# A change to a kernel

A Trainium2 kernel in raw Bass. Each change is traced through the code before it is run; then its result is given, and at the end why.

## The inputs

From the reference program:

~~~python
D_MODEL = 1024
BATCH = 1
SEQ = 256
DEPTH = 1
M_HEADS = 4
M_HEAD_DIM = 128
M_WIDTH = M_HEADS * M_HEAD_DIM
M_CONV = 4
M_CHUNK = 64
A_HEADS = 8
A_HEAD_DIM = 64
A_WIDTH = A_HEADS * A_HEAD_DIM
MOBA_BLOCK = 256
MOBA_TOPK = 3
Q_BLOCK = 64
ROPE_THETA = 10000.0
D_FF = ((8 * D_MODEL + 3 * 256 - 1) // (3 * 256)) * 256
N_MOD = 6
IN_SPLITS = (M_WIDTH, M_WIDTH, M_WIDTH, M_WIDTH, M_HEADS, M_HEADS, A_WIDTH, A_WIDTH, A_WIDTH, D_MODEL, D_MODEL)
D_IN = 4 * M_WIDTH + 2 * M_HEADS + 3 * A_WIDTH + 2 * D_MODEL
F_GATE_OFFSET = 4 * M_WIDTH + M_HEADS
RMS_EPS = 1e-6
POOL_WINDOWS = (2, 4, 8, 16)
N_POOL_GROUPS = len(POOL_WINDOWS)
POOL_GROUP_DIM = D_MODEL // 8
POOL_WIDTH = N_POOL_GROUPS * POOL_GROUP_DIM
SSD_WIDTH = D_MODEL
SSD_HEAD_DIM = 64
SSD_HEADS = SSD_WIDTH // SSD_HEAD_DIM
SSD_GROUPS = 2
HEADS_PER_GROUP = SSD_HEADS // SSD_GROUPS
SSD_STATE = 128
SSD_CONV = 4
SSD_CHUNK = 128
CONV_DIM = SSD_WIDTH + 2 * SSD_GROUPS * SSD_STATE
PEER_HEADS = 8
D_KEY = 256
def setup_inputs(seed=0):
    out = dict(first_inputs(seed))
    for name, value in second_inputs(seed + 1).items():
        if name != "x":
            out[name + "_2"] = value
    return out
def setup_inputs(seed=0):
    import zlib
    import numpy as np
    out = dict(_drawn_inputs(seed))
    spreads = {}
    factors = {'ada_b': 2.704,
     'norm1_g': 8.0,
     'norm2_g': 7.099,
     'conv_b': 64.0,
     'm_norm_g': 8.0,
     'norm_mix_2': 6.003,
     'norm_ffn_2': 22.064,
     'pool_b_2': 8.0,
     'pool_scale_2': 3.61,
     'conv_b_2': 21.836,
     'd_skip_2': 200.0,
     'ssd_norm_2': 36.118,
     'norm_final_2': 25.711}
    for name, (base, spread) in spreads.items():
        noise = np.random.default_rng([zlib.crc32(name.encode()), seed]).standard_normal(out[name].shape)
        drawn = base * np.exp(spread * noise) if base else spread * noise
        out[name] = jnp.asarray(drawn.astype(out[name].dtype))
    for name, factor in factors.items():
        out[name] = (out[name] * factor).astype(out[name].dtype)
    return out
~~~

## The kernel

This version passes the check below. Parts that the changes do not touch are left out, as marked.

~~~python
from contextlib import ExitStack, contextmanager
import concourse.bass as bass
from concourse import mybir
F32 = mybir.dt.float32
F32R = mybir.dt.float32r
I32 = mybir.dt.int32
U32 = mybir.dt.uint32
ALU = mybir.AluOpType
ACT = mybir.ActivationFunctionType
AX = mybir.AxisListType
P = 128
T = 256
NT = T // P
D = 1024
KC = D // P
MH, MD = 4, 128
# ... lines 17 to 20 left out
SH, SP = 16, 64
# ... lines 22 to 27 left out
QH, NK, TOPK = 8, 128, 16
# ... lines 29 to 33 left out
MAGIC = 12582912.0
TWO_PI = (6.28125, 0.0019350051879882812, 3.0199157663446432e-07)
PI_BELOW = 3.1415925
Z_MO, Z_GA, Z_GB, Z_N = 8, 12, 20, 28
TOK_BLOCKS = 4
COLS = {}
for _name, _width in (
    ("ada_b", 48), ("norm1", 8), ("norm2", 8), ("normf", 8), ("b_feat", Z_N), ("conv_w", 32), ("conv_b", 8),
    ("m_norm", 4), ("ada_b2", 48), ("norm_mix", 8), ("norm_ffn", 8), ("norm_final", 8), ("pool_b", 4),
    ("pool_scale", 4), ("conv_w2", 48), ("conv_b2", 12), ("d_skip", 8), ("ssd_norm", 8), ("b_i", 1), ("b_f", 1),
    ("dt_bias", 1), ("a_log", 1), ("inv_freq", 32),
# ... lines 45 to 59 stand in the diff
DVE_LOWERS = 128
DVE_FIRST = 61
# ... lines 62 to 71 left out
A_AT, D_AT = starts(RING_A), starts(RING_D)
BESIDE_Z = {8: ("qkT", 0), 9: ("qkT", 2), 10: ("qkT", 4), 11: ("qkT", 6), 17: ("probsT", 0), 18: ("probsT", 2),
# ... lines 74 to 91 left out
def repeat(eng, times, per):
    before = {c: c.n for c in per}
    with eng.Fori(0, times) as i:
        for c, k in per.items():
            c.loop = i * k
        yield i
    for c, k in per.items():
        assert c.n - before[c] == k, (c.n - before[c], k)
        c.loop, c.n = None, before[c] + k * times
class Own:
    def __init__(self, eng, sem):
        self.eng, self.sem, self.count = eng, sem, Count()
# ... lines 104 to 110 left out
    def bank(self):
        n = self.count.n
        self.count.n += 1
        assert n >= BANKS or self.count.loop is None
        if n >= BANKS:
            self.pe.wait_ge(self.drained, self.count.value(BANKS))
        return self.psum[:, n % BANKS, :]
    def full(self, ins):
        ins.then_inc(self.ready, 1)
# ... lines 120 to 122 left out
    def bank(self):
        n = self.count.n
        self.count.n += 1
        self.eng.wait_ge(self.ready, self.count.value())
        return self.psum[:, n % BANKS, :]
    def free(self, ins, settle=False):
        ins.then_inc(self.drained, 1)
        if settle:
            self.eng.wait_ge(self.drained, self.count.value())
def two_mixers_program(nc, x, c, c_2, pos, cols_in, bias_tok, pool_w, keys, ada, ada2, gates, tok, feat, proj,
                       wout, gateup, down, dt, win2, wout2, query, expert_down, expert_up, out):
    with ExitStack() as ctx:
# ... lines 135 to 137 left out
        def sem(name):
            if name not in sems:
                sems[name] = ctx.enter_context(nc.semaphore(name))
            return sems[name]
# ... lines 142 to 146 left out
        def at_place(name, at, n, dt=F32):
            return nc.alloc_sbuf_tensor_at(name, [P, n], dt, offset=map_at + 4 * at)
        RAW, HI, LO, X_AT, M_AT, H_AT, ARENA = 0, 4096, 6144, 8192, 10240, 12288, 16384
# ... lines 150 to 152 left out
        xT = at_place("xT", X_AT, KC * T)[:, :].rearrange("p (k t) -> p k t", t=T)
        mT = at_place("mT", M_AT, KC * T)[:, :].rearrange("p (k t) -> p k t", t=T)
        spare = at_place("spare", M_AT, 2048)
        h_hi = at_place("h_hi", H_AT, KC * T, F32R)[:, :].rearrange("p (k t) -> p k t", t=T)
        h_lo = at_place("h_lo", H_AT + KC * T, KC * T, F32R)[:, :].rearrange("p (k t) -> p k t", t=T)
        arena = at_place("arena", ARENA, 32768)
        ident = sb("ident", [P, P])
        ones = sb("ones", [P, P])
# ... lines 161 to 163 left out
        mods = sb("mods", [P, 2, 48])
        scale_cols = sb("scale_cols", [P, 2, KC])
        eps = sb("eps", [P, 1])
        late = sb("late", [P, 2304])
        taken = [0]
        def part(tensor, at, *shape):
            n = 1
            for s in shape:
                n *= s
            v = tensor[:, at:at + n]
            names = "abcd"[:len(shape)]
            if len(shape) > 1:
                v = v.rearrange(f"p ({' '.join(names)}) -> p {' '.join(names)}",
                                **{k: s for k, s in zip(names[1:], shape[1:])})
            return v
        def temp(*shape):
            at = taken[0]
            n = 1
            for s in shape:
                n *= s
            taken[0] += n
# ... lines 185 to 193 stand in the diff
        v_ext = temp(NT, MH, MD + 1)
        xn = temp(KC, T)
# ... lines 196 to 199 left out
        trig = temp(4, NT, 32)
# ... lines 201 to 204 left out
        def split_in(name, at, n):
            return [at_place(name + k, ARENA + at + i * n * T, n * T, F32R)[:, :].rearrange("p (k t) -> p k t", t=T)
                    for i, k in enumerate(("_hi", "_lo"))]
        yaT = part(arena, TOKS_AT, 4, T)
# ... lines 209 to 215 stand in the diff
        f_hi, f_lo = [at_place(n, ARENA + at, FC * T, F32R)[:, :].rearrange("p (k t) -> p k t", t=T)
                      for n, at in (("f_hi", F_AT + FC * T), ("f_lo", TOKS_AT + 2048 + 1024 + 1032 + 2048))]
        assert F_AT + 2 * FC * T <= TOKS_AT + 2048 + 1024 + 1032
        after = ADA_SLOTS * D + 2 * D
# ... lines 220 to 247 left out
        mix_hi, mix_lo = split_in("mix", ADA_SLOTS * D + 4096, MIXC)
        picks_r = at_place("picks_r", ARENA + DECAY_AT, SH, F32R)[:, :]
# ... lines 250 to 256 stand in the diff
        def row(i):
            return late[:, i * T:(i + 1) * T]
        r_i, r_f, r_abs, r_e, r_u, r_t, r_l, r_s = [row(i) for i in range(8)]
# ... lines 260 to 272 left out
        posf = part(small, 200, 2)
        rinv = sb("rinv", [P, T])
        rms = sb("rms", [P, T])
        inv_diag = rms[:, :].rearrange("p (t n) -> p t n", t=NT)
        x_diag = rinv[:, :].rearrange("p (t n) -> p t n", t=NT)
        pos_i = sb("pos_i", [P, NT], I32)
# ... lines 279 to 295 left out
        GROUPS = 2
# ... lines 297 to 299 left out
        def col(name, j=0, n=1, parts=P):
            a, w = COLS[name]
            assert j + n <= w
            return cols[0:parts, a + j:a + j + n]
# ... lines 304 to 306 left out
        ada_full = [sem(f"ada_full{s}") for s in range(ADA_SLOTS)]
        hi_ready, lo_ready, half_used, ada_used = sem("hi_ready"), sem("lo_ready"), sem("half_used"), sem("ada_used")
        a_ready, a_drained = sem("a_ready"), sem("a_drained")
        d_ready, d_drained = sem("d_ready"), sem("d_drained")
# ... lines 311 to 318 stand in the diff
                units.n += 1
                if n >= SLOTS:
                    v = 2 * (n - SLOTS) + 2
                    sp.wait_ge(lo_ready, v if units.loop is None else units.loop * 2 + v)
                sp.dma_start(raw[:, n % SLOTS * 1024:(n % SLOTS + 1) * 1024], src).then_inc(raw_full[n % SLOTS], 16)
            def load_ada(src):
                n = adas.n
                adas.n += 1
                if n >= ADA_SLOTS:
                    sp.wait_ge(ada_used, adas.value(ADA_SLOTS))
                sp.dma_start(ada_ring[:, n % ADA_SLOTS, :], src).then_inc(ada_full[n % ADA_SLOTS], 16)
            def stream(src, n, beside=None):
                turns, rest = divmod(n, 4)
                with repeat(sp, turns, {units: 4, adas: 4} if beside else {units: 4}) as i:
                    for j in range(4):
                        load(src(i * 4 + j))
                        if beside:
# ... lines 336 to 360 stand in the diff
                    load(gateup[i * 8 + (j + 4)])
# ... lines 362 to 387 left out
        def _(pool):
# ... lines 389 to 409 left out
            for first, n in ((0, DVE_FIRST), (DVE_LAST, UNITS - DVE_LOWERS - DVE_LAST)):
                halves.n = 2 * first
                if first:
                    pool.wait_ge(lo_ready, halves.n)
# ... lines 414 to 417 left out
        def _(act):
            A = Empty(act, psA, a_ready, a_drained)
            own = Own(act, sem("act_own"))
# ... lines 421 to 426 stand in the diff
                next_stage.n += 1
            next_stage.n = 0
            def split_half():
                n = halves.n
                halves.n += 1
                if n >= SLOTS:
                    act.wait_ge(half_used, halves.value(SLOTS) + next_stage.n)
# ... lines 434 to 438 left out
            def split(n_units=1):
                for _ in range(2 * n_units):
                    split_half()
# ... lines 442 to 446 left out
            def roots_of(name):
# ... lines 448 to 450 left out
                if name == "ssq_both":
# ... lines 452 to 454 left out
                    nc.scalar.activation(roots[:, 1, :], sums[:, 1, :], ACT.Sqrt,
                                         bias=eps_both).then_inc(sem("roots"), 1)
                else:
                    nc.scalar.activation(roots[:, 0, :], b[:, 0:NT], ACT.Sqrt,
                                         bias=eps[:, 0:1]).then_inc(sem("roots"), 1)
            def norm_modulated(name, sq, shifts, ready):
                squares(xT[:, :, :], sq, ready)
                roots_of(name)
                for j in range(KC):
                    norm_modulated.n += 1
                    act.wait_ge(sem("xn_ready"), norm_modulated.n)
# ... lines 466 to 502 stand in the diff
                    nc.scalar.activation(convT[:, j, :], convT[:, j, :], ACT.Silu,
                                         bias=col("conv_b", j)).then_inc(sem("m_qk"), 1)
            def softmax_exp(first):
                act.wait_ge(sem("nmx"), first // 4 + 1)
                for h in range(first, first + 2):
                    for t in range(NT):
                        p = probs[:, h, 0:P] if t == 0 else probs[:, h, P:3 * P]
                        k = h * NT + t
                        nc.scalar.activation(p, p, ACT.Exp, bias=nmx[:, k:k + 1], scale=AD ** -0.5,
                                             accum_out=sums[:, k:k + 1]).then_inc(sem("exps"), 1)
            def m_decay_exp(first):
                for h in range(first, first + 2):
                    act.wait_ge(sem("m_args"), h + 1)
                    for t in range(NT):
                        a = mw[:, h, 0:T] if t == 0 else mw[:, h, T:3 * P]
                        nc.scalar.activation(a, a, ACT.Exp, bias=m_cols[:, 0, h, t:t + 1]).then_inc(sem("m_w"), 1)
            def z_sigmoid(a, b):
                act.wait_ge(a_drained, MIXER_BANKS["z", b - 1] + 1)
                nc.scalar.activation(zT[:, a:b, :], zT[:, a:b, :], ACT.Sigmoid).then_inc(sem("sig_ready"), 1)
            def m_root():
                act.wait_ge(sem("m_ms"), 1)
                nc.scalar.activation(m_stat[:, 3, :], m_stat[:, 2, :], ACT.Sqrt, bias=eps[:, 0:1],
# ... lines 525 to 531 stand in the diff
            for u in range(8, Z_N):
                split_half()
                A.free(nc.scalar.activation(zT[:, u, :], A.bank()[:, 0:T], ACT.Identity,
                                            bias=col("b_feat", u)))
                if u in BESIDE_Z:
                    step, first = BESIDE_Z[u]
# ... lines 538 to 707 left out
        def _(dve):
# ... lines 709 to 717 left out
            def ada_block(which, j):
                n = ada_n.n
                ada_n.n += 1
                s = n % ADA_SLOTS
                at = 16 * (n // ADA_SLOTS + 1)
                dve.wait_ge(ada_full[s], at if ada_n.loop is None else ada_n.loop * 4 + at)
                V.scalar_tensor_tensor(out=ada_ring[:, s, :], in0=ada_ring[:, s, :], scalar=1.0,
                                       in1=c_row[:, which, :], op0=ALU.mult, op1=ALU.mult,
                                       accum_out=mods[:, which, bass.ds(j, 1)]).then_inc(ada_used, 1)
# ... lines 727 to 735 left out
            def ada_bias(which, lo, hi, bias, blocks):
                dve.wait_ge(ada_used, blocks)
                own(V.tensor_tensor(mods[:, which, lo * KC:hi * KC], mods[:, which, lo * KC:hi * KC],
                                    col(bias, lo * KC, (hi - lo) * KC), ALU.add))
            def gains(which, k, vec, name):
                own(V.scalar_tensor_tensor(out=scale_cols[:, k, :], in0=mods[:, which, vec * KC:(vec + 1) * KC],
                                           scalar=1.0, in1=col(name, 0, KC), op0=ALU.add, op1=ALU.mult))
# ... lines 743 to 748 left out
            def inverse_root(name):
                which = 1 if name == "ssq_both" else 0
                norms.n += 1
                dve.wait_ge(sem("roots"), norms.n)
                diagonal(inv_diag, roots[:, which, :], inverses[:, which, :], "inv_diag")
                dve.wait_ge(sem("inv_rows"), norms.n)
                return psA[:, A_AT[name] % BANKS, T:2 * T]
            def scaled(dst, src, gain, inverse, signal, first=0):
                for j in range(KC):
                    V.scalar_tensor_tensor(out=dst[:, j, :], in0=src[:, j, :], scalar=gain[:, j:j + 1],
                                           in1=inverse, op0=ALU.mult, op1=ALU.mult).then_inc(sem(signal), 1)
# ... lines 760 to 766 stand in the diff
                                               in1=inverse, op0=ALU.mult,
                                               op1=ALU.mult).then_inc(sem("xn_ready"), 1)
                    if j >= 1:
                        norm_modulated.n += 1
                        dve.wait_ge(sem("h_hi"), norm_modulated.n)
                        V.scalar_tensor_tensor(out=h_lo[:, j - 1, :], in0=xn_[:, j - 1, :],
                                               scalar=shift[:, j - 1:j], in1=h_hi[:, j - 1, :].bitcast(F32),
                                               op0=ALU.add, op1=ALU.subtract).then_inc(sem("h_lo"), 1)
                dve.sem_inc(a_drained, 1)
# ... lines 776 to 791 stand in the diff
            Dr.free(V.tensor_scalar(r_f[0:MH, :], b[32:32 + MH, 0:T], col("b_f", parts=MH), None, ALU.add),
                    settle=True)
            def log1p_exp(k, n, beside=None):
# ... lines 795 to 797 left out
                V.tensor_scalar(r_u[0:n, :], r_e[0:n, :], 1.0, None, ALU.add).then_inc(sem("row_u"), 1)
# ... lines 799 to 803 left out
                own(V.reciprocal(r_abs[0:n, :], r_u[0:n, :]))
# ... lines 805 to 865 stand in the diff
                for k in range(2):
# ... lines 867 to 870 left out
                for back in range(CONV):
                    for k in range(2):
# ... lines 873 to 875 left out
                        else:
                            dve.wait_ge(own.sem, own.count.value(1 if back < CONV - 1 else 1 - k))
                            ins = V.scalar_tensor_tensor(out=dst[:, j + k, back:T], in0=banks[k][:, 0:T - back],
                                                         scalar=tap, in1=dst[:, j + k, back:T],
                                                         op0=ALU.mult, op1=ALU.add)
                        if back < CONV - 1:
                            ins.then_inc(own.sem, 1)
# ... lines 883 to 905 stand in the diff
            for h in range(MH):
                b = Dr.bank()
# ... lines 908 to 913 stand in the diff
                for t in range(NT):
# ... lines 915 to 953 left out
            for j in range(KC):
                Dr.free(V.tensor_tensor(mT[:, j, :], Dr.bank()[:, 0:T], zT[:, Z_GA + j, :], ALU.mult))
                Dr.free(V.tensor_tensor(xn[:, j, :], Dr.bank()[:, 0:T], zT[:, Z_GB + j, :], ALU.mult), settle=True)
# ... lines 957 to 962 stand in the diff
            def residual(j, bank, gate_col):
                return V.scalar_tensor_tensor(out=xT[:, j, :], in0=bank, scalar=gate_col[:, j:j + 1],
                                              in1=xT[:, j, :], op0=ALU.mult, op1=ALU.add)
            def residual_all(gate_col):
                for k in range(BANKS):
                    b = Dr.bank()
# ... lines 969 to 978 stand in the diff
                    lower_weights()
# ... lines 980 to 984 left out
            V.tensor_scalar(both[:, 1, :], both[:, 1, :], EPS, None, ALU.add).then_inc(sem("both_w"), 1)
# ... lines 986 to 988 left out
            def up_chunk(j, behind=True):
                b = Dr.bank()
                dve.wait_ge(a_drained, j + (A_AT["gate"] + 1))
# ... lines 992 to 997 stand in the diff
                    ada_block(1, j - 2)
# ... lines 999 to 1003 left out
            V.tensor_tensor(picks_r, ident[:, 0:SH], ident[:, LOW_ROWS:LOW_ROWS + SH],
                            ALU.add).then_inc(sem("decay_consts"), 1)
# ... lines 1006 to 1239 left out
        def _(pe):
# ... lines 1241 to 1254 left out
            def stage_ends():
                pe.drain().then_inc(half_used, 1)
            def product(o, w, m, start, stop, opens=False):
                first = mm(o, w[0], m[0], start=start, stop=False, skip_group_check=True)
                if opens:
                    begun(first)
                mm(o, w[0], m[1], start=False, stop=False, skip_group_check=True)
                return mm(o, w[1], m[0], start=False, stop=stop, skip_group_check=True)
# ... lines 1263 to 1289 left out
            def unit(R, rhs, ready=None, beside=None):
                b = R.bank()
                for h in range(2):
                    done = half_blocks(b, half(), rhs, 4 * h, h == 1, ready)
                    if h == 1:
                        R.full(done)
                    if beside:
                        beside(h)
# ... lines 1298 to 1325 left out
            def row_blocks(n, rhs, ready, behind_first=None):
# ... lines 1327 to 1337 left out
                for j in range(rest):
                    one(turns * 4 + 1 + j)
# ... lines 1340 to 1359 stand in the diff
                b = Dr.bank()
                for k, src in ((0, r_i), (1, r_e)):
                    for t in range(NT):
                        at = (k * NT + t) * MH
                        last = nc.tensor.transpose(b[:, at:at + MH], src[0:MH, t * P:(t + 1) * P],
# ... lines 1365 to 1371 stand in the diff
                    last = nc.tensor.transpose(b[:, t * P:(t + 1) * P],
                                               toks[:, t, z * 512 + pr * P:z * 512 + (pr + 1) * P], ident[:, :])
                A.full(last)
            def attn_scores(h):
                pe.wait_ge(a_drained, MIXER_BANKS["qkT", 2 * (h // 2) + 1] + 1)
# ... lines 1377 to 1382 left out
                pe.wait_ge(sem("neg_m"), 1)
# ... lines 1384 to 1397 left out
            def attn_out(pr):
                b = A.bank()
                for z in range(2):
                    h = 2 * pr + z
                    pe.wait_ge(a_drained, MIXER_BANKS["probsT", h] + 1)
# ... lines 1403 to 1405 left out
                    last = mm(o[:, P:T], v_tok[:, 1, h * AD:(h + 1) * AD], probsT[:, h, T:3 * P],
                              start=False, stop=True, skip_group_check=True)
# ... lines 1408 to 1413 stand in the diff
                Dr.full(mm(b[:, MD + 1:2 * (MD + 1)], mw[:, h, T:3 * P], v_ext[:, 1, h, :], start=False, stop=True))
# ... lines 1415 to 1446 left out
            columns(A, 44, h_parts, Dr, ready=lambda k: (sem("h_lo"), KC + k + 1))
# ... lines 1448 to 1450 left out
            unit(Dr, h_parts, lambda k: (sem("h_lo"), 2 * KC + k + 1))
# ... lines 1452 to 1532 left out
                unit(A, h_parts, (lambda k: (sem("h_lo"), 3 * KC + k + 1)) if j == 0 else None)
# ... lines 1534 to 1594 left out
def kernel(**inputs):
# ... lines 1596 to 1610 left out
    w_in, b_in = a["w_in"][0], a["b_in"][0]
# ... lines 1612 to 1618 stand in the diff
    win2 = np.concatenate([w_in2[:, 1536:3072], w_in2[:, 512:1536], w_in2[:, 0:512]], axis=1)
    down = a["expert_down_2"][0].reshape(P, P, KC, P)
    down = np.ascontiguousarray(down.transpose(1, 3, 2, 0)).reshape(P, P, D)
# ... lines 1622 to 1639 left out
    arrays = {
        "x": np.ascontiguousarray(a["x"][0].T.reshape(KC, P, T).transpose(1, 0, 2)),
# ... lines 1642 to 1648 stand in the diff
        "keys": np.ascontiguousarray(keys.reshape(16, NK, P).transpose(2, 0, 1)),
# ... lines 1650 to 1671 left out
~~~

## The check

Each version is built for the chip and then run in the instruction-level simulator with its race detector on. The run must end, and the outputs must be finite and agree with the reference within bounds. A version can fail by a data race, a semaphore race, a deadlock, NaN or inf, wrong values, a read of memory that it has not written, or a refusal by the build. The simulator fills memory that was never written with NaN and refuses most reads of bytes that still belong to an earlier tile.

## Change 1, to the kernel above

~~~diff
--- before.py
+++ after.py
@@ -45,15 +45,15 @@
 ):
     COLS[_name] = (sum(w for _, w in COLS.values()), _width)
 NCOLS = sum(w for _, w in COLS.values())
-STREAM = (("gates", 1), ("tok", 16), ("feat", 28), ("proj", 8), ("wout", 8), ("gateup", 44), ("down", 22),
+STREAM = (("tok", 16), ("gates", 1), ("feat", 28), ("proj", 8), ("wout", 8), ("gateup", 44), ("down", 22),
           ("dt", 1), ("win2", 24), ("wout2", 12), ("query", 16), ("expert_down", 128), ("expert_up", 128))
 UNITS = sum(n for _, n in STREAM)
 SLOTS = 4
 HALF = 512
-RING_A = (("ssq1", 1), ("mixers", 40), ("ssq2", 1), ("gate", 22),
+RING_A = (("ssq1", 1), ("tok_v", 4), ("mixers", 40), ("ssq2", 1), ("gate", 22),
           ("ssq_both", 1), ("win2_z", 8), ("ssd_decay", 20), ("x_scale", 1), ("ssq_ssd", 1), ("ssq_ffn", 1), ("query", 16),
           ("experts", 128), ("ssq_final", 1))
-RING_D = (("gates", 1), ("tok", 8), ("qk", 8), ("gate_cols", 1), ("attn_scores", 8), ("m_decay", 4), ("m_scores", 4),
+RING_D = (("tok_qk", 4), ("gates", 1), ("qk", 8), ("gate_cols", 1), ("attn_scores", 8), ("m_decay", 4), ("m_scores", 4),
           ("m_out", 4), ("ymT", 4), ("proj", 16), ("wout", 8), ("up", 22), ("down", 4), ("dt", 1), ("xbc", 12), ("dt_cols", 1),
           ("xs_tok", 4), ("cb", 2), ("ssd", 8), ("pool", 4), ("wout2", 4), ("scores", 16), ("picksT", 3))
 BANKS = 4
@@ -185,9 +185,13 @@
             assert taken[0] <= 32768, taken[0]
             return part(arena, at, *shape)
         ADA_SLOTS = 4
+        LOW_ROWS = 32
         ada_ring = temp(ADA_SLOTS, D)
         c_row = temp(2, D)
-        b_tok = temp(TOK_BLOCKS, 512)
+        BIAS_AT = taken[0]
+        bias_rows = temp(2048)
+        bias_r = at_place("bias_r", ARENA + BIAS_AT + 512, 512, F32R)[:, :]
+        block_r = at_place("block_r", ARENA + BIAS_AT + 1024, TOK_BLOCKS, F32R)[:, :]
         zT = temp(Z_N, T)
         toks = temp(NT, 2 * 512)
         v_tok = temp(NT, 512)
@@ -209,7 +213,6 @@
         ymT = part(arena, TOKS_AT + 1024, MH, T)
         PROBS_AT = TOKS_AT + 2048 + 1024 + NT * MH * (MD + 1) + 2048 + 2048 + 2048
         y_hi, y_lo = split_in("y", PROBS_AT - 2048, 8)
-        turn = part(xn.rearrange("p a b -> p (a b)"), 0, 2, 2, 16, 32)
         mw = part(xn.rearrange("p a b -> p (a b)"), 0, MH, 3 * P)
         F_AT = ADA_SLOTS * D + 2 * D + 2048
         fT = part(arena, F_AT, FC, T)
@@ -250,7 +253,6 @@
         u_rows = at_place("u_rows", ARENA + DECAY_AT + 16, 3 * P, F32R)[:, :]
         mask_r = at_place("mask_r", ARENA + DECAY_AT + 16 + 3 * P, 3 * P, F32R)[:, :]
         ident_r = at_place("ident_r", ARENA + DECAY_AT + 16 + 6 * P, P, F32R)[:, :]
-        LOW_ROWS = 32
         u_hi, u_lo = [at_place(n, H_AT + k * 1024, 1024, F32R)[:, :].rearrange("p (k t) -> p k t", t=T)
                       for k, n in enumerate(("u_hi", "u_lo"))]
         U = arena[:, :].rearrange("p (e t) -> p e t", t=T)
@@ -311,8 +313,12 @@
         block = ctx.enter_context(nc.Block())
         @block.sync
         def _(sp):
+            sp.dma_start(pos_i[:, :], pos[:, :]).then_inc(sem("pos_in"), 16)
             sp.dma_start(cols[:, :], cols_in[:, :]).then_inc(sem("cols_in"), 16)
             sp.dma_start(c_row[:, 0, :], c.broadcast_to([P, D])).then_inc(sem("c_in"), 16)
+            sp.dma_start(bias_rows[0:LOW_ROWS + TOK_BLOCKS, 0:512], bias_tok[:, :]).then_inc(sem("bias_in"), 16)
+            for z in range(2):
+                sp.dma_start(xT[:, 4 * z:4 * z + 4, :], x[:, 4 * z:4 * z + 4, :]).then_inc(sem(f"x_in{z}"), 16)
             units, adas = Count(), Count()
             def load(src):
                 n = units.n
@@ -336,25 +342,27 @@
                             load_ada(beside(i * 4 + j))
                 for j in range(turns * 4, n):
                     load(src(j))
-            for j in range(ADA_SLOTS):
-                load_ada(ada[j])
-            sp.dma_start(xT[:, :, :], x[:, :, :]).then_inc(sem("x_in"), 16)
+            for kc in range(KC):
+                load_ada(ada[kc])
+                load_ada(ada[KC + kc])
+                for pair in range(2):
+                    load(tok[2 * kc + pair])
             load(gates[0])
-            with repeat(sp, 3, {adas: 4}) as i:
-                for j in range(4):
-                    load_ada(ada[i * 4 + (j + 4)])
-            for j in range(4):
-                load(tok[j])
-            sp.dma_start(pos_i[:, :], pos[:, :]).then_inc(sem("pos_in"), 16)
-            sp.dma_start(b_tok, bias_tok.rearrange("a b -> () (a b)").broadcast_to([P, 2048]).rearrange(
-                "p (a b) -> p a b", a=TOK_BLOCKS)).then_inc(sem("b_tok_in"), 16)
-            sp.dma_start(c_row[:, 1, :], c_2.broadcast_to([P, D])).then_inc(sem("c_in"), 16)
-            stream(lambda u: tok[u + 4], 12, lambda u: ada[u + 16])
-            stream(lambda u: feat[u], 8, lambda u: ada[u + 28])
-            stream(lambda u: feat[u + 8], 4, lambda u: ada[u + 36])
-            stream(lambda u: feat[u + 12], 16)
-            stream(lambda u: proj[u], 8)
-            stream(lambda u: wout[u], 8)
+            ada_behind = {4: 1, 5: 1, 6: 1, 7: 1, 14: 2, 15: 2, 16: 2, 17: 2, 21: 1, 23: 1, 25: 1, 27: 1}
+            for u in range(Z_N):
+                load(feat[u])
+                for _ in range(ada_behind.get(u, 0)):
+                    load_ada(ada[adas.n])
+                if u == 12:
+                    sp.dma_start(c_row[:, 1, :], c_2.broadcast_to([P, D])).then_inc(sem("c_in"), 16)
+            for u in range(8):
+                load(proj[u])
+                if u >= 6:
+                    load_ada(ada[adas.n])
+            for u in range(8):
+                load(wout[u])
+                if u < 4 or u in (5, 6):
+                    load_ada(ada[adas.n])
             stream(lambda u: gateup[u], 4)
             for i in range(5):
                 for j in range(8):
@@ -421,6 +429,9 @@
             def silu_c(k):
                 act.wait_ge(sem("c_in"), 16 * (k + 1))
                 nc.scalar.activation(c_row[:, k, :], c_row[:, k, :], ACT.Silu).then_inc(sem("c_act"), 1)
+            act.wait_ge(sem("bias_in"), 16)
+            low_rows = slice(0, LOW_ROWS + TOK_BLOCKS)
+            nc.scalar.copy(bias_r[low_rows, :], bias_rows[low_rows, 0:512]).then_inc(sem("bias_hi"), 1)
             silu_c(0)
             halves = Count()
             def next_stage():
@@ -466,37 +477,52 @@
                     nc.scalar.activation(h_hi[:, j, :], sq[:, j, :], ACT.Identity, bias=shifts[:, j:j + 1],
                                          scale=1.0).then_inc(sem("h_hi"), 1)
             norm_modulated.n = 0
-            split(1)
             act.wait_ge(sem("eps_set"), 1)
-            norm_modulated("ssq1", xn, mods[:, 0, 0:KC], lambda k: (sem("x_in"), 16))
-            def log1p_exp(k):
+            for k in range(KC // 2):
+                act.wait_ge(sem(f"x_in{k // 2}"), 16)
+                nc.scalar.activation(xn[:, 2 * k:2 * k + 2, :], xT[:, 2 * k:2 * k + 2, :], ACT.Square,
+                                     scale=D ** -0.5).then_inc(sem("x_squares"), 1)
+            A.free(nc.scalar.activation(rms[:, :], A.bank()[:, 0:T], ACT.Sqrt, bias=eps[:, 0:1]))
+            act.wait_ge(sem("angles"), 1)
+            nc.scalar.activation(trig[:, 0:2, :, :], trig[:, 0:2, :, :], ACT.Sin).then_inc(sem("trig"), 1)
+            for j in range(KC):
+                split(1)
+                act.wait_ge(sem("xn_ready"), j + 1)
+                nc.scalar.activation(xn[:, j, :], xn[:, j, :], ACT.Identity, bias=mods[:, 0, j:j + 1],
+                                     scale=scale_cols[:, 0, j:j + 1]).then_inc(sem("h_full"), 1)
+                act.wait_ge(sem("h_full"), j + 1)
+                nc.scalar.copy(h_hi[:, j, :], xn[:, j, :]).then_inc(sem("h_hi"), 1)
+                split(1)
+            norm_modulated.n = KC
+            def log1p_exp(k, between=None):
                 n = MH if k == 0 else SH
                 act.wait_ge(sem("row_abs"), k + 1)
                 nc.scalar.activation(r_e[0:n, :], r_abs[0:n, :], ACT.Exp, scale=-1.0).then_inc(sem("row_exp"), 1)
-                if k == 0:
-                    split(1)
+                if between:
+                    between()
                 act.wait_ge(sem("row_u"), k + 1)
                 nc.scalar.activation(r_l[0:n, :], r_u[0:n, :], ACT.Ln).then_inc(sem("row_ln"), 1)
-            split(2)
-            next_stage()
-            log1p_exp(0)
-            split(2)
-            act.wait_ge(sem("m_rows"), 1)
-            nc.scalar.activation(r_e[0:MH, :], r_t[0:MH, :], ACT.Exp, scale=-1.0).then_inc(sem("exp_m"), 1)
             split(1)
-            act.wait_ge(sem("angles"), 1)
-            nc.scalar.activation(trig[:, 0:2, :, :], trig[:, 0:2, :, :], ACT.Sin).then_inc(sem("trig"), 1)
-            silu_c(1)
-            with repeat(act, 3, {halves: 8}):
-                split(4)
-            next_stage()
-            for j in range(2 * MH):
+            for t in range(NT):
+                A.free(nc.scalar.copy(v_tok[:, t, :], A.bank()))
+            split(1)
+            for t in range(NT):
+                A.free(nc.scalar.copy(v_ext[:, t, :, 0:MD], A.bank().rearrange("p (h d) -> p h d", h=MH)))
+            def qk_bias(j):
                 split(1)
                 at = D_AT["qk"] + j
                 act.wait_ge(d_ready, at + 1)
                 b = psD[:, at % BANKS, :]
                 nc.scalar.activation(b[:, T:2 * T], b[:, 0:T], ACT.Identity,
                                      bias=col("b_feat", j)).then_inc(sem("qk_biased"), 1)
+            split(1)
+            qk_bias(0)
+            log1p_exp(0, lambda: qk_bias(1))
+            for j in range(2, 7):
+                qk_bias(j)
+            act.wait_ge(sem("m_rows"), 1)
+            nc.scalar.activation(r_e[0:MH, :], r_t[0:MH, :], ACT.Exp, scale=-1.0).then_inc(sem("exp_m"), 1)
+            qk_bias(7)
             def m_silu(first):
                 for j in range(first, first + 4):
                     act.wait_ge(d_drained, D_AT["qk"] + j + 1)
@@ -525,7 +551,10 @@
                                      scale=1.0 / MD).then_inc(sem("m_rms"), 1)
             def upper_y(j):
                 nc.scalar.copy(y_hi[:, j, :], ymT[:, j, :] if j < MH else yaT[:, j - MH, :]).then_inc(sem("y_hi"), 1)
-            beside = {10: lambda: m_silu(0), 11: lambda: m_silu(4), 12: lambda: softmax_exp(0),
+            def last_silus():
+                m_silu(4)
+                silu_c(1)
+            beside = {10: lambda: m_silu(0), 11: last_silus, 12: lambda: softmax_exp(0),
                       13: lambda: softmax_exp(2), 14: lambda: softmax_exp(4), 15: lambda: softmax_exp(6),
                       16: lambda: m_decay_exp(0), 17: lambda: m_decay_exp(2), 19: lambda: z_sigmoid(Z_MO, 14),
                       20: lambda: z_sigmoid(14, 20), 23: m_root, 25: lambda: z_sigmoid(20, 25)}
@@ -760,7 +789,7 @@
                 dve.wait_ge(sem(signal), first + KC)
                 dve.sem_inc(a_drained, 1)
             def norm_modulated(name, xn_, gain, shift):
-                inverse = inverse_root(name) if name != "ssq1" else inverse_1
+                inverse = inverse_root(name)
                 for j in range(KC + 1):
                     if j < KC:
                         V.scalar_tensor_tensor(out=xn_[:, j, :], in0=xT[:, j, :], scalar=gain[:, j:j + 1],
@@ -776,16 +805,75 @@
             norm_modulated.n = 0
             def lower(dst, src, upper, signal):
                 V.tensor_tensor(dst, src, upper.bitcast(F32), ALU.subtract).then_inc(sem(signal), 1)
+            low = slice(LOW_ROWS, LOW_ROWS + TOK_BLOCKS)
+            V.tensor_tensor(block_r, ident[:, 0:TOK_BLOCKS], ident[:, LOW_ROWS:LOW_ROWS + TOK_BLOCKS],
+                            ALU.add).then_inc(sem("bias_lo"), 1)
+            dve.wait_ge(sem("bias_hi"), 1)
+            V.tensor_tensor(bias_r[low, :], bias_rows[low, 0:512], bias_r[low, :].bitcast(F32),
+                            ALU.subtract).then_inc(sem("bias_lo"), 1)
+            dve.wait_ge(sem("pos_in"), 16)
+            own(V.tensor_copy(posf, pos_i[:, :]))
+            for t in range(NT):
+                own(V.tensor_scalar(trig[:, 2, t, :], col("inv_freq", 0, 32), posf[:, t:t + 1], None, ALU.mult))
+            ang = trig[:, 2, :, :]
+            for k, quarter in ((0, 0.25), (1, 0.0)):
+                r = trig[:, k, :, :]
+                own(V.tensor_scalar(trig[:, 3, :, :], ang, 1.0 / 6.283185307179586, quarter, ALU.mult, ALU.add))
+                own(V.tensor_scalar(trig[:, 3, :, :], trig[:, 3, :, :], MAGIC, -MAGIC, ALU.add, ALU.add))
+                for n, piece in enumerate(TWO_PI):
+                    own(V.scalar_tensor_tensor(out=r, in0=trig[:, 3, :, :], scalar=-piece, in1=ang if n == 0 else r,
+                                               op0=ALU.mult, op1=ALU.add))
+                if quarter:
+                    own(V.tensor_scalar(r, r, 1.5707963267948966, None, ALU.add))
+                last = V.tensor_scalar(r, r, PI_BELOW, -PI_BELOW, ALU.min, ALU.max)
+                if k == 0:
+                    own(last)
+            last.then_inc(sem("angles"), 1)
+            for k in range(2):
+                dve.wait_ge(sem("x_squares"), 2 * k + 2)
+                own(V.tensor_tensor(xn[:, 4 * k:4 * k + 2, :], xn[:, 4 * k:4 * k + 2, :],
+                                    xn[:, 4 * k + 2:4 * k + 4, :], ALU.add))
+            own(V.tensor_tensor(xn[:, 0:2, :], xn[:, 0:2, :], xn[:, 4:6, :], ALU.add))
+            V.tensor_tensor(xn[:, 0, :], xn[:, 0, :], xn[:, 1, :], ALU.add).then_inc(sem("x_sums"), 1)
+            def inverted(j):
+                V.tensor_tensor(xn[:, j, :], xT[:, j, :], rinv[:, :], ALU.mult).then_inc(sem("x_inverted"), 1)
+            def first_h_lo(j):
+                dve.wait_ge(sem("h_hi"), j + 1)
+                lower(h_lo[:, j, :], xn[:, j, :], h_hi[:, j, :], "h_lo")
             dve.wait_ge(sem("c_act"), 1)
-            with repeat(dve, 3, {ada_n: 4}) as i:
-                for j in range(4):
-                    ada_block(0, i * 4 + j)
-            inverse_1 = inverse_root("ssq1")
-            for j in range(12, 16):
+            shift_scale = mods[:, 0, 0:2 * KC].rearrange("p (v k) -> p v k", v=2)
+            shift_scale_b = col("ada_b", 0, 2 * KC).rearrange("p (v k) -> p v k", v=2)
+            for j in range(KC):
                 ada_block(0, j)
-            ada_bias(0, 0, 2, "ada_b", 16)
-            gains(0, 0, 1, "norm1")
-            norm_modulated("ssq1", xn, scale_cols[:, 0, :], mods[:, 0, 0:KC])
+                if j >= 1:
+                    first_h_lo(j - 1)
+                ada_block(0, KC + j)
+                dve.wait_ge(ada_used, 2 * j + 2)
+                own(V.tensor_tensor(shift_scale[:, :, j:j + 1], shift_scale[:, :, j:j + 1],
+                                    shift_scale_b[:, :, j:j + 1], ALU.add))
+                if j == 0:
+                    dve.wait_ge(a_drained, A_AT["ssq1"] + 1)
+                    own(V.reciprocal(rinv[:, :], rms[:, :]))
+                    inverted(0)
+                dve.wait_ge(sem("x_inverted"), j + 1)
+                V.scalar_tensor_tensor(out=scale_cols[:, 0, j:j + 1], in0=mods[:, 0, KC + j:KC + j + 1], scalar=1.0,
+                                       in1=col("norm1", j), op0=ALU.add, op1=ALU.mult).then_inc(sem("xn_ready"), 1)
+                if j < KC - 1:
+                    inverted(j + 1)
+            first_h_lo(KC - 1)
+            norm_modulated.n = KC
+            dve.wait_ge(sem("trig"), 1)
+            for b in range(2):
+                for t in range(NT):
+                    bank = Dr.bank()
+                    turned = bank.rearrange("p (g d) -> p g d", d=32)
+                    dst = toks[:, t, b * 512:(b + 1) * 512]
+                    cos, sin = [trig[:, z, t, :].unsqueeze(1).broadcast_to([P, 16, 32]) for z in range(2)]
+                    V.tensor_tensor(dst.rearrange("p (g d) -> p g d", d=32), turned, cos, ALU.mult)
+                    own(V.tensor_tensor(turned, turned, sin, ALU.mult))
+                    d, s = [v.rearrange("p (h z d) -> p z h d", z=2, d=32) for v in (dst, bank)]
+                    own(V.tensor_tensor(d[:, 0, :, :], d[:, 0, :, :], s[:, 1, :, :], ALU.subtract))
+                    Dr.free(V.tensor_tensor(d[:, 1, :, :], d[:, 1, :, :], s[:, 0, :, :], ALU.add), settle=True)
             own(V.memset(r_s[0:SH, :], 0.0))
             b = Dr.bank()
             V.tensor_scalar(r_i[0:MH, :], b[0:MH, 0:T], col("b_i", parts=MH), None, ALU.add)
@@ -805,61 +893,6 @@
                 own(V.tensor_tensor(r_t[0:n, :], r_t[0:n, :], r_abs[0:n, :], ALU.mult))
                 dve.wait_ge(sem("row_ln"), k + 1)
                 own(V.tensor_tensor(r_l[0:n, :], r_l[0:n, :], r_t[0:n, :], ALU.add))
-            log1p_exp(0, MH)
-            R = slice(0, MH)
-            own(V.scalar_tensor_tensor(out=r_f[R, :], in0=r_f[R, :], scalar=0.0, in1=r_l[R, :],
-                                       op0=ALU.min, op1=ALU.subtract))
-            own(V.tensor_tensor_scan(r_abs[R, :], r_f[R, :], r_s[R, :], 0.0, ALU.add, ALU.add))
-            own(V.tensor_tensor(r_i[R, :], r_i[R, :], r_abs[R, :], ALU.subtract))
-            own(V.tensor_tensor_scan(r_u[R, :], r_i[R, :], r_i[R, :], 0.0, ALU.max, ALU.max))
-            V.tensor_tensor(r_t[R, :], r_abs[R, :], r_u[R, :], ALU.add).then_inc(sem("m_rows"), 1)
-            V.tensor_scalar(r_f[R, :], r_u[R, :], -1.0, None, ALU.mult).then_inc(sem("neg_m"), 1)
-            dve.wait_ge(sem("pos_in"), 16)
-            own(V.tensor_copy(posf, pos_i[:, :]))
-            for t in range(NT):
-                own(V.tensor_scalar(trig[:, 2, t, :], col("inv_freq", 0, 32), posf[:, t:t + 1], None, ALU.mult))
-            ang = trig[:, 2, :, :]
-            for k, quarter in ((0, 0.25), (1, 0.0)):
-                r = trig[:, k, :, :]
-                own(V.tensor_scalar(trig[:, 3, :, :], ang, 1.0 / 6.283185307179586, quarter, ALU.mult, ALU.add))
-                own(V.tensor_scalar(trig[:, 3, :, :], trig[:, 3, :, :], MAGIC, -MAGIC, ALU.add, ALU.add))
-                for n, piece in enumerate(TWO_PI):
-                    own(V.scalar_tensor_tensor(out=r, in0=trig[:, 3, :, :], scalar=-piece, in1=ang if n == 0 else r,
-                                               op0=ALU.mult, op1=ALU.add))
-                if quarter:
-                    own(V.tensor_scalar(r, r, 1.5707963267948966, None, ALU.add))
-                last = V.tensor_scalar(r, r, PI_BELOW, -PI_BELOW, ALU.min, ALU.max)
-                if k == 0:
-                    own(last)
-            last.then_inc(sem("angles"), 1)
-            dve.wait_ge(sem("b_tok_in"), 16)
-            def other_mods(first):
-                for j in range(first, first + 4):
-                    ada_block(0, j)
-            for b in range(2):
-                for t in range(NT):
-                    Dr.free(V.tensor_tensor(toks[:, t, b * 512:(b + 1) * 512], Dr.bank(), b_tok[:, b, :], ALU.add),
-                            settle=True)
-                other_mods(16 + 4 * b)
-            dve.wait_ge(sem("trig"), 1)
-            for t in range(NT):
-                halves = toks[:, t, 0:1024].rearrange("p (h z d) -> p z h d", z=2, d=32)
-                cos = trig[:, 0, t, :].unsqueeze(1).broadcast_to([P, 16, 32])
-                sin = trig[:, 1, t, :].unsqueeze(1).broadcast_to([P, 16, 32])
-                for z in range(2):
-                    V.tensor_tensor(turn[:, 0, z, :, :], halves[:, z, :, :], cos, ALU.mult)
-                    own(V.tensor_tensor(turn[:, 1, z, :, :], halves[:, z, :, :], sin, ALU.mult))
-                V.tensor_tensor(halves[:, 0, :, :], turn[:, 0, 0, :, :], turn[:, 1, 1, :, :],
-                                ALU.subtract).then_inc(sem("roped"), 1)
-                V.tensor_tensor(halves[:, 1, :, :], turn[:, 0, 1, :, :], turn[:, 1, 0, :, :],
-                                ALU.add).then_inc(sem("roped"), 1)
-                dve.wait_ge(sem("roped"), 2 * t + 2)
-            for t in range(NT):
-                Dr.free(V.tensor_tensor(v_tok[:, t, :], Dr.bank(), b_tok[:, 2, :], ALU.add))
-            other_mods(24)
-            for t in range(NT):
-                Dr.free(V.tensor_tensor(v_ext[:, t, :, 0:MD], Dr.bank().rearrange("p (h d) -> p h d", h=MH),
-                                        b_tok[:, 3, :].rearrange("p (h d) -> p h d", h=MH), ALU.add))
             def conv_pair(j, dst, weights, at, biased=None):
                 w = COLS[weights][0]
                 banks = []
@@ -883,23 +916,31 @@
                             own.count.n += 1
                         else:
                             Dr.free(ins)
-            for j in range(0, 2 * MH, 2):
-                ada_block(0, j + 28)
-                ada_block(0, j + 29)
+            def conv_qk(j):
                 conv_pair(j, convT, "conv_w", T, sem("qk_biased"))
+            log1p_exp(0, MH, lambda: conv_qk(0))
+            conv_qk(2)
+            R = slice(0, MH)
+            own(V.scalar_tensor_tensor(out=r_f[R, :], in0=r_f[R, :], scalar=0.0, in1=r_l[R, :],
+                                       op0=ALU.min, op1=ALU.subtract))
+            own(V.tensor_tensor_scan(r_abs[R, :], r_f[R, :], r_s[R, :], 0.0, ALU.add, ALU.add))
+            own(V.tensor_tensor(r_i[R, :], r_i[R, :], r_abs[R, :], ALU.subtract))
+            own(V.tensor_tensor_scan(r_u[R, :], r_i[R, :], r_i[R, :], 0.0, ALU.max, ALU.max))
+            V.tensor_tensor(r_t[R, :], r_abs[R, :], r_u[R, :], ALU.add).then_inc(sem("m_rows"), 1)
+            V.tensor_scalar(r_f[R, :], r_u[R, :], -1.0, None, ALU.mult).then_inc(sem("neg_m"), 1)
+            conv_qk(4)
+            conv_qk(6)
             b = Dr.bank()
             Dr.free(V.tensor_copy(m_cols.rearrange("p k h t -> p k t h"),
                                   b[:, 0:16].rearrange("p (k t h) -> p k t h", k=2, t=NT)), settle=True)
             dve.sem_inc(sem("m_cols"), 1)
-            dve.wait_ge(sem("c_act"), 2)
             for h in range(AH):
                 b = Dr.bank()
                 own(V.tensor_tensor_reduce(probs[:, h, 0:P], b[:, 0:P], mask_ts[:, P:T], 1.0, LOWEST,
                                            ALU.add, ALU.max, mx[:, 2 * h:2 * h + 1]))
                 Dr.free(V.tensor_tensor_reduce(probs[:, h, P:3 * P], b[:, P:3 * P], mask_ts[:, :], 1.0, LOWEST,
                                                ALU.add, ALU.max, mx[:, 2 * h + 1:2 * h + 2]), settle=True)
-                if h % 2 == 1:
-                    ada_block(0, h // 2 + 36)
+                ada_block(0, h + 16)
                 if h % 4 == 3:
                     V.tensor_scalar(nmx[:, 2 * h - 6:2 * h + 2], mx[:, 2 * h - 6:2 * h + 2], -(AD ** -0.5), None,
                                     ALU.mult).then_inc(sem("nmx"), 1)
@@ -908,6 +949,7 @@
                 V.tensor_tensor(mw[:, h, T:3 * P], b[:, P:T], mask_st[:, 0:P], ALU.add)
                 Dr.free(V.tensor_tensor(mw[:, h, 0:T], b[:, 0:T], mask_st[:, :], ALU.add), settle=True)
                 dve.sem_inc(sem("m_args"), 1)
+                ada_block(0, h + 24)
             dve.wait_ge(sem("exps"), AH * NT)
             own(V.reciprocal(rsums, sums))
             for h in range(AH):
@@ -957,6 +999,8 @@
                 V.tensor_tensor(mT[:, j, :], mT[:, j, :], xn[:, j, :], ALU.add).then_inc(sem("merged"), 1)
                 if j >= 2:
                     lower_m(j - 2)
+                if 1 <= j < 7:
+                    ada_block(0, j + 27)
             lower_m(KC - 2)
             lower_m(KC - 1)
             ada_bias(0, 2, 3, "ada_b", 24)
@@ -969,10 +1013,12 @@
                     residual(2 * k, b[:, 0:T], gate_col)
                     Dr.free(residual(2 * k + 1, b[:, T:2 * T], gate_col), settle=True)
             for j in range(KC):
-                if j == 4:
+                if j == 6:
                     ada_bias(0, 3, 5, "ada_b", 40)
                     gains(0, 1, 4, "norm2")
                 Dr.free(residual(j, Dr.bank()[:, 0:T], mods[:, 0, 2 * KC:3 * KC]), settle=True)
+                if j < 6:
+                    ada_block(0, j + 34)
                 if j == KC - 2:
                     lows.n = 2 * DVE_FIRST
                     dve.wait_ge(lo_ready, lows.n)
@@ -992,6 +1038,7 @@
                 Dr.free(V.tensor_tensor(fT[:, j, :], b[:, 0:T], fT[:, j, :], ALU.mult))
                 if behind:
                     f_lower(j - 1)
+            dve.wait_ge(sem("c_act"), 2)
             for j in range(FC):
                 lower_weights()
                 if 2 <= j:
@@ -1340,20 +1387,29 @@
                 one(n - 1, last=True)
                 stage_ends()
             pe.wait_ge(sem("consts"), 1)
-            ssq(xn)
             h_parts = (h_hi, h_lo)
-            unit(Dr, h_parts, lambda k: (sem("h_lo"), k + 1))
-            stage_ends()
-            for _ in range(TOK_BLOCKS):
-                bs = [Dr.bank() for _ in range(NT)]
-                for kc in range(KC):
+            def tok_bank(R, block):
+                b = R.bank()
+                rows = slice(0, LOW_ROWS + TOK_BLOCKS)
+                mm(b, block_r[rows, block:block + 1].broadcast_to([LOW_ROWS + TOK_BLOCKS, P]), bias_r[rows, :],
+                   start=True, stop=False, skip_group_check=True)
+                return b
+            pe.wait_ge(sem("bias_lo"), 2)
+            banks = [[tok_bank(Dr, block) for _ in range(NT)] for block in range(2)]
+            b = A.bank()
+            pe.wait_ge(sem("x_sums"), 1)
+            A.full(mm(b[:, 0:T], ones[:, :], xn[:, 0, :], start=True, stop=True))
+            banks += [[tok_bank(A, block) for _ in range(NT)] for block in range(2, TOK_BLOCKS)]
+            for kc in range(KC):
+                pe.wait_ge(sem("h_lo"), kc + 1)
+                for block in range(TOK_BLOCKS):
                     w = half()
                     for t in range(NT):
-                        last = product(bs[t], [part_[:, kc, t * P:(t + 1) * P] for part_ in h_parts], w,
-                                       start=kc == 0, stop=kc == KC - 1, opens=t == 0)
+                        last = product(banks[block][t], [part_[:, kc, t * P:(t + 1) * P] for part_ in h_parts], w,
+                                       start=False, stop=kc == KC - 1, opens=t == 0)
                         if kc == KC - 1:
-                            Dr.full(last)
-            stage_ends()
+                            (Dr if block < 2 else A).full(last)
+            unit(Dr, h_parts)
             columns(Dr, 2 * MH, h_parts, ends=False)
             def gate_cols():
                 pe.wait_ge(sem("exp_m"), 1)
@@ -1365,7 +1421,7 @@
                                                    ident[0:MH, 0:MH])
                 Dr.full(last)
             def turn_qk(j):
-                pe.wait_ge(sem("roped"), 2 * NT)
+                pe.wait_ge(d_drained, D_AT["tok_qk"] + 2 * NT)
                 b = A.bank()
                 z, pr = j % 2, j // 2
                 for t in range(NT):
@@ -1408,6 +1464,7 @@
                 A.full(last)
             def m_out(h):
                 pe.wait_ge(d_drained, D_AT["m_scores"] + h + 1)
+                pe.wait_ge(a_drained, A_AT["tok_v"] + 2 * NT)
                 b = Dr.bank()
                 mm(b[:, 0:MD + 1], mw[:, h, 0:P], v_ext[:, 0, h, :], start=True, stop=True)
                 mm(b[:, MD + 1:2 * (MD + 1)], mw[:, h, P:T], v_ext[:, 0, h, :], start=True, stop=False)
@@ -1612,7 +1669,9 @@
     tok_cols = [slice(2056 + 512 * k, 2568 + 512 * k) for k in range(3)] + [slice(1024, 1536)]
     feat_cols = [slice(0, 1024), slice(1536, 2048), slice(3592, 5640)]
     tok = np.stack([w_in[:, s] for s in tok_cols])
-    tok = np.ascontiguousarray(tok.reshape(4, 4, 2, P, 512).transpose(0, 1, 3, 2, 4)).reshape(16, P, D)
+    tok = np.ascontiguousarray(tok.reshape(2, 2, KC, P, 512).transpose(2, 0, 3, 1, 4)).reshape(16, P, D)
+    bias_tok = np.zeros((36, 512), f32)
+    bias_tok[0:4] = bias_tok[32:36] = np.stack([b_in[s] for s in tok_cols])
     w_gate, w_up = a["w_gate"][0], a["w_up"][0]
     gate_up = np.stack([w_gate.reshape(D, FC, P), w_up.reshape(D, FC, P)], axis=2).reshape(D, 2 * FF)
     w_in2 = a["w_in_2"][0]
@@ -1642,7 +1701,7 @@
         "c": a["c"], "c_2": a["c_2"],
         "pos": np.ascontiguousarray(a["positions"][0].reshape(NT, P).T),
         "cols_in": cols,
-        "bias_tok": np.stack([b_in[s] for s in tok_cols]),
+        "bias_tok": bias_tok,
         "gates": padded([(w_in[:, 2048:2052], 0), (w_in[:, 2052:2056], 32)]),
         "dt": padded([(w_in2[:, 3072:3088], 0)]),
         "pool_w": np.ascontiguousarray(a["pool_w_2"][0].transpose(1, 0, 2)),
~~~

### Trace

1. The hunks, in order.
- Tables: the stream puts tok before gates. RING_A gains tok_v 4 after ssq1. RING_D becomes tok_qk 4, gates 1, qk 8.
- Layout: b_tok becomes bias_rows with bias_r and block_r inside it. turn goes, and LOW_ROWS moves up.
- SP: pos, bias and two x halves load first. ada/tok are interleaved, and ada blocks are spread over feat, proj and wout.
- ACT: bias rounding, new first norm, v_tok/v_ext copies, qk_bias, silu_c(1) at u=11.
- DVE: block_r, low bias, early angles, per-kc norm, rope out of PSUM, ada blocks moved, new conv order.
- PE: bias matmuls, eight tok banks open at once, gates after tok, two stage_ends gone, new waits.
- Host: tok repacked, bias_tok [36,512].

2. Space and aliases. BIAS_AT = 4096+2048 = 6144. bias_rows data takes 0..511, bias_r 512..1023, block_r 1024..1027, inside the same 2048 floats, so zT still starts at 8192. No growth.

3. Does the bias come out right? Host rows 0..3 and 32..35 hold it, other rows 0. ACT waits `bias_in` 16 and writes bias_r rows 0..35. DVE waits `bias_hi` 1 and overwrites rows 32..35 with value minus rounded. block_r column k is 1 on rows k and 32+k, so K=36 gives hi+lo. PE waits `bias_lo` 2, covering both DVE writes. Both F32R operands are written under F32R names. The output is [128,512], one bank.

4. Is ident ready for block_r? It is now read at the start of the printed DVE body. PE waits `consts` itself; DVE's former first reads followed PE through `roots`. DVE's prologue (709 to 717, 727 to 735) is left out, and so is the producer of ident. The same holds for `cols_in` before col("inv_freq"). Undecided by the printed lines; it remains a risk.

5. PSUM rings. D indices 0..3 are tok_qk. A index 0 is ssq1, and 1..4 are tok_v. Index 4 falls on bank 0 and waits a_drained >= 1, which ACT's Sqrt gives after reading rms. A.full for ssq1 precedes that wait, so there is no cycle. Each bias matmul has start=True over its whole bank and the products use start=False; the Trainium skill on PSUM says the first clears the bank's bits and later ones accumulate. No second start hits an open bank.

6. First norm. ACT squares pairs k=0..3; DVE waits `x_squares` 2 and 4, folds 8 chunks to 1, and `x_sums` releases PE. inverted(0) overwrites xn[:,0] after a_drained 1, so after PE read it. For j=0: ada blocks 0 and 8, ada_used >= 2, bias add on columns 0 and 8, then `xn_ready` 1 behind `x_inverted` 1. ACT modulates, waits `h_full` 1, rounds to h_hi; DVE reads xn and h_hi behind `h_hi` 1. j=7 uses blocks 7 and 15, ada_used 16, and first_h_lo(7) follows the loop. Both norm_modulated.n become 8, matching 8 increments. norms.n and roots both lose one count; the PE ssq counter is not printed.

7. Can the tok loop lock? ACT j=1 splits halves 4,5 before h_hi[1], needing halves 0,1 used; kc=0 needs only h_lo 1, issued by DVE in trip 1. Halves 6,7 need half 4 begun, hence h_lo 2, which needs h_hi 2, already issued. At j=7 halves 30,31 need half 28 begun, hence h_lo 8, free likewise. SP: ada 8,9 for j=4 sit behind tok 6,7, which need units 2,3 lowered, reachable by then. No cycle appears.

8. Split count. 16 in the loop, 3 after, 8 in qk_bias: 27 units, so feat 0..9 are split. The former sequence 1+2+1+2+1+12+8 is also 27. Two next_stage and two stage_ends leave together. The body of begun is left out.

9. qk section. D_AT["qk"] = 5. The gates bank (4) waits d_drained 1, from the rope. DVE's conv_qk(0) needs `qk_biased` 2; ACT issues bias 1 between exp and ln, before its `row_u` wait. Feat 3 (index 8) waits d_drained 5, the gates drain. `m_rows` comes after conv_qk(2), which needs biases 2 and 3, all ahead of ACT's wait. `exp_m` precedes qk_bias(7), whose split of feat 9 needs feat 8 begun; gate_cols (index 13) waits d_drained 10, which conv_qk(4) reaches. This closes.

10. Rope. dst = x·cos, then bank = x·sin in place. own waits, then x0cos − x1sin and x1cos + x0sin. Each instruction has one PSUM input, as the Trainium skill's PSUM page demands. No read-after-write here lacks a wait.

11. v_tok and v_ext. ACT copies them at a_drained 2..5. m_out waits 1+4 = 5. attn_out's probsT wait is on a mixers index above 5, so it covers v_tok.

12. Later ada blocks. SP: 16 + 16 in feat + 2 in proj + 6 in wout = 40. DVE: 16 + 8 + 4 + 6 + 6 = 40. ACT at u=14 needs nmx 2, so DVE block 23, loaded after feat[15]; that load needs feat[11] lowered and ada_used 20, both earlier. At u=17 block 26 follows feat[17], which needs feat[13]. Proj block 33 follows proj[7], needing proj[3]. Block 39 (j=5) follows wout[6], needing wout[2]. ada_bias at j=6 sees 40. silu_c(1) at u=11 needs the DMA behind feat[12], which needs feat[8]. DVE waits `c_act` 2 before any ada_block(1).

13. Host order. transpose(2,0,3,1,4) gives index 2kc+pair with two blocks inside, the order in which PE takes halves. Blocks 0,1 go to D, and 2,3 to v_tok and v_ext.

14. Weighing. The printed lines close every count, bank and order followed. The riskiest new access is the in-place xn chain, closed by a_drained 1, `xn_ready`, `h_full` and `h_hi`. What remains is the early read of ident and cols on DVE, whose waits are not printed; if absent, a race would come first. The forecast is a pass.

Verdict before the run: it passes the check (chance of passing: 70 in 100).

### Result

The version passed the check.

## Why change 1 passed

A near version deadlocked:

~~~text
DeadlockException: Deadlock detected!
simulate(): machine quiescent with 33 timeline(s) still parked — deadlock:
  core 0 I-1558: parked on SemWait { wait: SyncWait { sync_type: semaphore, id: 158, ant_name: Some("xn_ready"), wait_mode: sem_ge_imm, wait_value: Some(9), wait_reg: None }, receive_overhead_ns: 8 }
  core 0 I-294: parked on SemWait { wait: SyncWait { sync_type: semaphore, id: 109, ant_name: Some("lo_ready"), wait_mode: sem_ge_imm, wait_value: Some(126), wait_reg: None }, receive_overhead_ns: 0 }
[cut]
~~~

From that version to this one:

~~~diff
--- before.py
+++ after.py
@@ -488,5 +488,5 @@
             for j in range(KC):
                 split(1)
-                act.wait_ge(sem("gains"), j + 1)
+                act.wait_ge(sem("xn_ready"), j + 1)
                 nc.scalar.activation(xn[:, j, :], xn[:, j, :], ACT.Identity, bias=mods[:, 0, j:j + 1],
                                      scale=scale_cols[:, 0, j:j + 1]).then_inc(sem("h_full"), 1)
@@ -516,4 +516,5 @@
                 nc.scalar.activation(b[:, T:2 * T], b[:, 0:T], ACT.Identity,
                                      bias=col("b_feat", j)).then_inc(sem("qk_biased"), 1)
+            split(1)
             qk_bias(0)
             log1p_exp(0, lambda: qk_bias(1))
@@ -857,5 +858,5 @@
                 dve.wait_ge(sem("x_inverted"), j + 1)
                 V.scalar_tensor_tensor(out=scale_cols[:, 0, j:j + 1], in0=mods[:, 0, KC + j:KC + j + 1], scalar=1.0,
-                                       in1=col("norm1", j), op0=ALU.add, op1=ALU.mult).then_inc(sem("gains"), 1)
+                                       in1=col("norm1", j), op0=ALU.add, op1=ALU.mult).then_inc(sem("xn_ready"), 1)
                 if j < KC - 1:
                     inverted(j + 1)
~~~

The easiest place to break was the count that the first norm leaves behind. ACT sets `norm_modulated.n = KC`, so the next norm's first wait is `xn_ready` at 8 + 1 = 9. The first norm must therefore raise `xn_ready` 8 times itself. It does: `scale_cols[:, 0, j:j + 1]` is written with `.then_inc(sem("xn_ready"), 1)` once per trip for KC = 8 trips, and ACT waits `j + 1`.

The near version put those 8 increments on `gains`. Were DVE to reach the second norm, it would raise `xn_ready` for j = 0 and j = 1 and stop on `h_hi` at 9, so `xn_ready` would reach 2 while ACT waits for 9. The message shows that wait (I-1558, `xn_ready`, value 9). I-294's wait for `lo_ready` 126 needs unit 62 lowered, which DVE does in `lower_weights()` right before the second norm: without `split(1)` ACT has split only 62 units (124 halves) when it enters that norm, so DVE waits there for `hi_ready` 125.

The second edit, `split(1)` before `qk_bias(0)`, restores the ACT total: 16 + 3 + 8 = 27 units, as the old code had (1 + 2 + 1 + 2 + 1 + 12 + 8). With 26, later splits run one unit late; what that alone does is not run. The rule, from the code: a counter preset on the waiting side must equal the increments made under that semaphore's name.

On a chip. No chip run of this version is shown, and a pass in the simulator leaves that open.

The trace in hindsight. The forecast was right. Steps 6 and 8 decided it: `xn_ready` raised once per trip and both `norm_modulated.n` set to 8, "matching 8 increments"; the near version breaks that. Step 8's 27 units recounts, covering the other differing line. Also recounted and right: `D_AT["qk"]` 5, the 40 ada blocks on SP and DVE, the `m_out` wait of 5, and the half numbers of step 7. One phrase of step 5 is false: ACT's Sqrt does not read `rms`, it reads the PSUM bank (`A.bank()[:, 0:T]`) and writes `rms`; the `a_drained` 1 that it gives, and so the argument for the reuse of bank 0, still holds. Step 4 left open whether ident and cols are ready on DVE, since the waits are in left-out lines; the pass settles that for the simulator. Step 6 left the PE ssq counter open and step 8 the body of begun; the run met no fault there.

To carry over. When a hand-written first pass replaces a shared routine and presets its counter, check for each semaphore that the routine waits on later that the new pass raises it, under that name, exactly as often as the preset says. Recount the units split ahead of the next section too.
